# A change to a kernel

A Trainium2 kernel in Tile. Each change is traced through the code before it is run; then its result is given, and at the end why.

## The inputs

From the reference program:

~~~python
D_MODEL = 1024
BATCH = 1
SEQ = 128
DEPTH = 2
DEC_BATCH = 1
DEC_SEQ = 256
PAST_LEN = 128
GRID_W = 64
HEAD_DIM = 64
N_MOD = 9
D_FF = 2816
FFN_RES = 0.5
H_A = 8
NA_ROWS = 8
NA_COLS = 16
NA_KEY_COLS = 2 * NA_COLS
C_B = 512
CONV_W = 3
C_POOL = 512
POOL_WINDOWS = (2, 4, 8, 16)
N_POOL = 4
HQ_D = 8
HKV_D = 2
GQA_GROUP = HQ_D // HKV_D
ROPE_BASE = 10000.0
Q_BLOCK = 128
N_EVEN = (DEPTH + 1) // 2
N_ODD = DEPTH // 2
EVEN_IN = 3 * H_A * HEAD_DIM + 3 * C_B
EVEN_MIX = H_A * HEAD_DIM + C_B
ODD_IN = C_POOL + (HQ_D + 2 * HKV_D) * HEAD_DIM
ODD_MIX = C_POOL + HQ_D * HEAD_DIM
RMS_EPS = 1e-6
NEG_INF = -1e30
kernel_name = "hybrid_diffusion_prefix_trunk_step"
_drawn_inputs = setup_inputs
def setup_inputs(seed: int = 0) -> dict:
    key = jax.random.key(seed)
    ks = jax.random.split(key, 32)
    D = D_MODEL
    def nrm(k, shape, s):
        return jax.random.normal(k, shape, jnp.float32) * s
    return {
        "x_prompt": nrm(ks[0], (BATCH, SEQ, D), 1.0),
        "x_sample": nrm(ks[1], (DEC_BATCH, DEC_SEQ, D), 1.0),
        "cache_a_k": nrm(ks[2], (DEC_BATCH, N_EVEN, H_A, PAST_LEN, HEAD_DIM), 1.0),
        "cache_a_v": nrm(ks[3], (DEC_BATCH, N_EVEN, H_A, PAST_LEN, HEAD_DIM), 1.0),
        "cache_d_k": nrm(ks[4], (DEC_BATCH, N_ODD, HKV_D, PAST_LEN, HEAD_DIM), 1.0),
        "cache_d_v": nrm(ks[5], (DEC_BATCH, N_ODD, HKV_D, PAST_LEN, HEAD_DIM), 1.0),
        "c": nrm(ks[6], (DEC_BATCH, D), 1.0),
        "c_ctx": nrm(ks[7], (D,), 1.0),
        "mod_w": nrm(ks[8], (DEPTH, D, N_MOD * D), 0.5 * D ** -0.5),
        "mod_b": nrm(ks[9], (DEPTH, N_MOD * D), 0.01),
        "norm_w": 1.0 + nrm(ks[10], (DEPTH, 6, D), 0.05),
        "ffn_w1": nrm(ks[11], (DEPTH, 2, D, 2 * D_FF), D ** -0.5),
        "ffn_w2": nrm(ks[12], (DEPTH, 2, D_FF, D), D_FF ** -0.5),
        "ev_w_in": nrm(ks[13], (N_EVEN, D, EVEN_IN), D ** -0.5),
        "ev_rpb": nrm(ks[14], (N_EVEN, H_A, 2 * NA_ROWS - 1, 2 * NA_COLS - 1), 0.1),
        "ev_conv_w": nrm(ks[15], (N_EVEN, CONV_W, C_B), CONV_W ** -0.5),
        "ev_conv_b": nrm(ks[16], (N_EVEN, C_B), 0.01),
        "ev_w_out": nrm(ks[17], (N_EVEN, EVEN_MIX, D), EVEN_MIX ** -0.5),
        "od_w_in": nrm(ks[18], (N_ODD, D, ODD_IN), D ** -0.5),
        "od_pool_w": nrm(ks[19], (N_ODD, N_POOL, C_POOL // N_POOL, C_POOL // N_POOL), (C_POOL // N_POOL) ** -0.5),
        "od_pool_scale": 1.0 + nrm(ks[20], (N_ODD, C_POOL), 0.05),
        "od_q_norm": 1.0 + nrm(ks[21], (N_ODD, HEAD_DIM), 0.05),
        "od_k_norm": 1.0 + nrm(ks[22], (N_ODD, HEAD_DIM), 0.05),
        "od_w_out": nrm(ks[23], (N_ODD, ODD_MIX, D), ODD_MIX ** -0.5),
    }
def setup_inputs(seed=0):
    import zlib
    import numpy as np
    out = dict(_drawn_inputs(seed))
    spreads = {}
    factors = {'cache_a_k': 2.936,
     'cache_d_k': 5.179,
     'cache_d_v': 4.203,
     'mod_b': 2.866,
     'ev_rpb': 8.0,
     'ev_conv_b': 8.0,
     'od_pool_scale': 4.589,
     'od_q_norm': 8.0}
    for name, (base, spread) in spreads.items():
        noise = np.random.default_rng([zlib.crc32(name.encode()), seed]).standard_normal(out[name].shape)
        drawn = base * np.exp(spread * noise) if base else spread * noise
        out[name] = __import__('jax').numpy.asarray(drawn.astype(out[name].dtype))
    for name, factor in factors.items():
        out[name] = (out[name] * factor).astype(out[name].dtype)
    return out
~~~

## The kernel

This version passes the check below. Parts that the changes do not touch are left out, as marked.

~~~python
from contextlib import ExitStack, contextmanager
import numpy as np
import concourse.bacc as bacc
import concourse.bass as bass
import concourse.tile as tile
from concourse import mybir
from concourse.bass_utils import run_bass_kernel_spmd
from concourse.masks import make_identity
F32 = mybir.dt.float32
F32R = mybir.dt.float32r
BF16 = mybir.dt.bfloat16
I32 = mybir.dt.int32
# ... lines 13 to 15 left out
P = 128
D = 1024
KC = D // P
NT = 3
TOK = NT * P
NF = 22
EPS = 1e-6
RS = -0.5
# ... lines 24 to 26 left out
HALF_BUFS = 3
class Trunk:
    def __init__(self, ctx, tc, io):
        self.ctx, self.tc, self.nc, self.io = ctx, tc, tc.nc, io
        nc = self.nc
        pool = lambda name, bufs=1, **kw: ctx.enter_context(tc.tile_pool(name=name, bufs=bufs, **kw))
        self.cp = pool("const")
        self.sp = pool("small", 2)
# ... lines 35 to 60 left out
        nc.vector.tensor_scalar(self.nwT, self.nwT, RS, None, op0=ALU.mult)
        for j in range(6):
            nc.vector.tensor_scalar(self.mbT[:, j, 1, :], self.mbT[:, j, 1, :], 1.0, None, op0=ALU.add)
        self.xh = self.cp.tile([P, KC, TOK], F32R, tag="xh", name="xh")
        self.xl = self.cp.tile([P, KC, TOK], F32R, tag="xl", name="xl")
        self.gates, self.shift, self.scale = {}, {}, {}
    def name(self, s):
        self.uid += 1
        return f"{s}_{self.uid}"
    def psum(self, bank):
        return self.pp.tile([P, 512], F32, tag=f"B{bank}", name=self.name(f"psB{bank}"))
# ... lines 72 to 75 left out
        self.index = {k: i for i, k in enumerate(order)}
        assert len(self.index) == len(order)
        self.loaded = 0
        self.raw = {}
# ... lines 80 to 84 left out
        self.half_alloc = {}
        self.prepped = 0
        self.live = set()
# ... lines 88 to 97 left out
    def load_upto(self, i):
        while self.loaded <= min(i, len(self.order) - 1) and len(self.raw) < RAW_BUFS:
            src, n = self.unit_src(self.order[self.loaded])
            raw = self.wp.tile([P, 2048], F32, tag="raw", name=self.name("raw"), bufs=RAW_BUFS)
# ... lines 102 to 104 left out
    def prep(self, count, defer=False):
        nc = self.nc
        later = []
        for _ in range(count):
            if self.prepped == len(self.half_list):
                break
            ih = self.half_list[self.prepped]
            i, h = ih
            special = ih in self.half_alloc
            self.load_upto(i)
            if i not in self.raw:
                break
            if not special:
                if len(self.live) == HALF_BUFS:
                    break
                self.live.add(ih)
            raw, n = self.raw[i]
            n2 = n // 2
            src = raw[:, h * n2 : (h + 1) * n2]
            if special:
                hi, lo = self.half_alloc.pop(ih)()
            else:
                hi = self.wp.tile([P, 1024], F32R, tag="whi", name=self.name("whi"), bufs=HALF_BUFS)
                lo = self.wp.tile([P, 1024], F32R, tag="wlo", name=self.name("wlo"), bufs=HALF_BUFS)
            hi, lo = hi[:, :n2], lo[:, :n2]
            nc.scalar.copy(hi, src)
            sub = lambda lo=lo, src=src, hi=hi: nc.vector.tensor_tensor(lo, src, hi.bitcast(F32), ALU.subtract)
            if defer:
                later.append(sub)
            else:
                sub()
            self.halves[ih] = (hi, lo)
            if h == 1:
# ... lines 138 to 143 stand in the diff
        self.load_upto(self.top + RAW_BUFS - 1)
        return i
    def half(self, key, h, ahead=HALF_BUFS - 1, hold=False):
        i = self.use(key)
        if self.current is not None:
            self.live.discard(self.current)
        need = self.half_pos[(i, h)] + 1 - self.prepped
        self.prep(max(0, need))
        assert (i, h) in self.halves, (key, h)
        self.prep(max(0, self.half_pos[(i, h)] + 1 + ahead - self.prepped))
        self.current = None if hold else (i, h)
        return self.halves.pop((i, h))
    def release(self, key, h):
        self.live.discard((self.index[key], h))
    def mod_begin(self, r, bank):
        if r % 3 == 2:
            self.mod_aux = self.sp.tile([P, 512], F32, tag="maux", name=self.name("maux"), bufs=1)
            self.nc.gpsimd.dma_start(self.mod_aux, self.io["mod_aux"][r // 3])
    def mod_pe(self, key, bank):
        _, r, u = key
        i = self.use(key)
        self.load_upto(i)
        raw, _ = self.raw.pop(i)
        if u == 0:
            self.mod_begin(r, bank)
            self.mod_ps = self.psum(bank)
        for kk in range(2):
            k = 2 * u + kk
            for g in range(4):
                self.nc.tensor.matmul(
                    self.mod_ps[32 * g : 32 * g + 32, 0:256], self.csT[:, k, :],
# ... lines 175 to 180 stand in the diff
        i = self.index[key]
        def piece(kk, c):
            def run():
                if kk == c == 0:
                    self.use(key)
                    self.load_upto(i)
                    if u == 0:
                        self.mod_begin(r, bank)
                        self.mod_acc = self.cp.tile([P, 2, D], F32, tag="macc", name=self.name("macc"))
                k = 2 * u + kk
                w = self.raw[i][0][:, kk * D : (kk + 1) * D]
                acc, sc = self.mod_acc[:, c, :], self.csT[:, k, c : c + 1]
                if k == 0:
                    nc.vector.tensor_scalar(acc, w, sc, None, op0=ALU.mult)
                else:
                    nc.vector.scalar_tensor_tensor(acc, w, sc, acc, op0=ALU.mult, op1=ALU.add)
                if kk == c == 1:
                    del self.raw[i]
            return run
        def reduce():
            self.mod_ps = self.psum(bank)
            for c in range(2):
                for g in range(4):
                    nc.tensor.matmul(
# ... lines 205 to 220 stand in the diff
            res = self.mod_vec(kind)
            for j in range(2):
                src = tp[:, j * P : (j + 1) * P].rearrange("p (g c) -> p c g", c=32)[:, 0:2, :]
                dst = res.rearrange("p c (g j) -> p c g j", j=2)[:, :, :, j]
                per = lambda v: v.rearrange("p (g j) -> p g j", j=2)[:, :, j].unsqueeze(1).to_broadcast([P, 2, 4])
                nc.vector.tensor_tensor(dst, src, per(self.mbT[:, s, kind, :]), ALU.add)
                if kind == 1:
                    nc.vector.tensor_tensor(dst, dst, per(self.nwT[:, s, :]), ALU.mult)
# ... lines 229 to 235 stand in the diff
                nc.gpsimd.dma_start(scr[c], rows.rearrange("(g c) n -> g c n", c=32)[:, c, :])
            gate = self.cp.tile([P, 2, D], F32, tag="gate", name=self.name("gate"))
            nc.gpsimd.dma_start(
                gate.rearrange("p c d -> p (c d)"),
                scr.rearrange("c g n -> (c g n)").partition_broadcast(P),
            )
            self.gates[s] = gate
    def rstd_of(self, ss, n=1, ss2=None):
# ... lines 244 to 256 left out
        if n == 1:
            nc.vector.scalar_tensor_tensor(a, y, y, v, op0=ALU.mult, op1=ALU.mult)
        else:
            nc.vector.tensor_tensor(a, y, y, ALU.mult)
            nc.vector.tensor_tensor(a, a, v, ALU.mult)
        nc.vector.scalar_tensor_tensor(z, a, 3.0, y, op0=ALU.subtract, op1=ALU.mult)
        return z
# ... lines 264 to 291 stand in the diff
        def squares():
            st["ss"] = self.squares([self.x[:, t, 0:512], self.x[:, t, 512:1024]])
        def rstd():
            st["z"] = self.rstd_of(st["ss"][:, 0:1], ss2=st["ss"][:, 1:2])
        def scale():
            xn = self.cp.tile([P, D], F32, tag="xn", name=self.name("xn"))
            nc.vector.tensor_scalar(xn[:, 0:512], self.x[:, t, 0:512], st["z"], None, op0=ALU.mult)
            nc.scalar.activation(xn[:, 512:], self.x[:, t, 512:], AF.Copy, scale=st["z"])
            return xn
        return squares, rstd, scale
    def transpose_x(self, xn, banks):
        tp = [self.psum(b) for b in banks]
# ... lines 304 to 307 left out
    def evac_steps(self, t, tp, s):
        nc = self.nc
        cond = 0 if t == 0 else 1
        st = {}
        def modulate():
            st["tmp"] = [self.sp.tile([P, 4, P], F32, tag=f"xtmp{q}", name=self.name("xtmp"), bufs=1)
                         for q in range(2)]
            for c in range(4):
                nc.vector.tensor_scalar(
                    st["tmp"][0][:, c, :], tp[0][:, c * P : (c + 1) * P],
                    self.scale[s][:, cond, c : c + 1], self.shift[s][:, cond, c : c + 1],
                    op0=ALU.mult, op1=ALU.add,
                )
                k = 4 + c
                nc.scalar.activation(
# ... lines 323 to 336 stand in the diff
    def order_end(self):
        self.ordered.close()
    def mm3(self, out, ah, al, bh, bl, first, last):
        nc = self.nc
# ... lines 341 to 347 stand in the diff
        chunks = [(k, h) for k in units for h in range(2)]
        for c, al in special.items():
            self.half_alloc[(self.index[chunks[c][0]], chunks[c][1])] = al
        def emit(t, c, w, last):
            wh, wl = w
            ah, al = act(c)
            for h in range(2):
                self.mm3(
# ... lines 356 to 374 stand in the diff
                for c in tail if t else ():
                    emit(t, c, ws[c], c == tail[-1])
                for f in self.post_steps(t, acc[t], s):
                    f()
                dst = self.io["y_prompt"] if t == 0 else self.io["y_sample"][(t - 1) * P : t * P]
                nc.sync.dma_start(dst, self.x[:, t, :])
            return None
        for f in self.post_steps(0, acc[0], s):
            f()
# ... lines 384 to 431 stand in the diff
        tc, nc = self.tc, self.nc
        es = ExitStack()
# ... lines 434 to 439 stand in the diff
        big = lambda: fp.tile([P, 3 * TOK], F32R, tag="g", name=self.name("g"), bufs=14)
        groups = {}
        def g_of(f):
            j = f // 3
            if j not in groups:
                if j < 7:
                    groups[j] = (big(), big())
# ... lines 447 to 452 left out
        def gate_up(f, pg, pu, cols):
            n = cols.stop - cols.start
            gh, gl = g_of(f)
            sil = sil_tile()
            nc.scalar.activation(sil[:, :n], pg[:, :n], AF.Silu)
            gt = fp.tile([P, TOK], F32, tag="gt", name=self.name("gt"), bufs=2)
            nc.vector.tensor_tensor(gt[:, :n], pu[:, :n], sil[:, :n], ALU.mult)
            self.split(gh[:, cols], gl[:, cols], gt[:, :n])
        def mm_half(ps2, w, h, cols):
            n = cols.stop - cols.start
            for gu in range(2):
                for kk in range(4):
                    k = 4 * h + kk
                    c0 = kk * 256 + gu * P
                    self.mm3(ps2[gu][:, :n], w[0][:, c0 : c0 + P], w[1][:, c0 : c0 + P],
                             self.xh[:, k, cols], self.xl[:, k, cols], k == 0, k == KC - 1)
        if s == 0:
            for u in range(3):
                gate_up(u, banks[2 * u], banks[2 * u + 1], slice(0, TOK))
# ... lines 472 to 494 stand in the diff
                    self.mm3(pn[u][:, 0:256], self.xh[:, k, t2], self.xl[:, k, t2], ws[n][0][:, c], ws[n][1][:, c],
                             k == 0, k == KC - 1)
                if h == 1:
                    gn = sil_tile()
                    nc.scalar.activation(gn[:, 0:P], pn[u][:, 0:P], AF.Silu)
                    nc.vector.tensor_tensor(gn[:, 0:P], pn[u][:, P:256], gn[:, 0:P], ALU.mult)
                    return u, gn
                return None
            def fold(u, gn):
                tp = self.psum(4 + u)
                nc.tensor.transpose(tp[:, 0:P], gn[:, 0:P], self.ident)
                gh, gl = g_of(u)
# ... lines 507 to 513 stand in the diff
                    todo.append(run_t2(n))
                    self.release(units[n // 2], n % 2)
# ... lines 516 to 545 stand in the diff
        nc, io = self.nc, self.io
        with self.tc.tile_pool(name="start", bufs=1, reuse_waits="tile") as tp:
            raw0 = {}
            def load(g):
                for v in range(2):
                    raw0[g, v] = tp.tile([P, KC, 256], F32, tag=f"m0_{g}_{v}", name=f"m0_{g}_{v}")
                    nc.sync.dma_start(raw0[g, v], io["mod_first"][g, v])
# ... lines 553 to 557 left out
            for t in range(NT):
                squares, rstd, scale = self.stat_steps(t)
                squares(), rstd()
                ps = self.transpose_x(scale(), (2 * t, 2 * t + 1))
# ... lines 562 to 566 left out
            banks = [self.psum(b) for b in range(6)]
            for g in range(4):
                po = self.psum(7)
                for v in range(2):
                    ps = self.psum(6)
# ... lines 572 to 575 left out
                    rows = self.sp.tile([P, 256], F32, tag="mrow", name=self.name("mrow"), bufs=1)
# ... lines 577 to 580 left out
                    for j in range(2):
                        k = 2 * g + j
                        src = po[:, 4 * v + 2 * j : 4 * v + 2 * j + 2]
# ... lines 584 to 589 left out
                for j in range(2):
                    k = 2 * g + j
                    tmp = self.sp.tile([P, TOK], F32, tag=f"xtmp{j}", name=self.name("xtmp"), bufs=1)
# ... lines 593 to 611 left out
    def softmax(self, mp, src, n, t_scale, neg, dst=None):
# ... lines 613 to 616 left out
        self.nc.scalar.activation(p, src, AF.Exp, bias=neg, scale=t_scale, accum_out=l)
# ... lines 618 to 625 left out
        nc.vector.tensor_reduce(m, src, axis=AX.X, op=ALU.max, negate=True)
# ... lines 627 to 629 left out
    def attention_steps(self, mp, qk, kk, vstat, bias_fn, qscale, mh, ml):
# ... lines 631 to 634 left out
        for n in range(len(items) + depth):
# ... lines 636 to 638 left out
            if n < len(items):
# ... lines 640 to 654 left out
                else:
# ... lines 656 to 658 left out
                    for g in range(2):
                        src = sp[:, g * P : (g + 1) * P]
                        qs = qscale(i, g, 0) if callable(qscale) else qscale
                        probs[n].append(self.softmax(mp, src, 128, qs, self.neg_max(src, qs)))
            m = n - depth
            if m >= 0:
                i, e, t = items[m]
                tp = self.psum(5)
# ... lines 667 to 694 left out
    def mixer(self, s, p1, p2, fill, rest):
        es, ea = ExitStack(), ExitStack()
        pool = lambda e, n: e.enter_context(self.tc.tile_pool(name=f"{n}{s}", bufs=1, reuse_waits="tile"))
        op = pool(es, "mix")
        mh = op.tile([P, 8, TOK], F32R, tag="mh", name=self.name("mh"))
        ml = op.tile([P, 8, TOK], F32R, tag="ml", name=self.name("ml"))
        self.more_pool = lambda e, n: pool(e, n)
        (self.even if s == 1 else self.odd)(p1, fill, rest, pool(ea, "att"), mh, ml)
# ... lines 703 to 711 stand in the diff
        for kk in range(rows):
            k = (2 * key[1] + h) * rows + kk
            for b, (c0, c1) in enumerate(blocks):
# ... lines 715 to 721 stand in the diff
        def early(n):
            k, h = halves[n]
            ws.append(self.half(k, h, ahead=0, hold=True))
            for t in range(2):
                self.moving(ps, k, h, ws[-1], rows, width, t, blocks)
        def late():
            ps[2] = [self.psum(b) for b in banks[2]]
            for n in range(3):
# ... lines 730 to 736 stand in the diff
            for t in range(NT):
                self.moving(ps, k, h, w, rows, width, t, blocks)
        return ps
    def proj_tile(self, key, h, bank, between=None):
        wh, wl = self.half(key, h)
        ps = self.psum(bank)
# ... lines 743 to 750 left out
    def even(self, p1, fill, rest, mp, mh, ml):
        nc, io = self.nc, self.io
# ... lines 753 to 757 left out
        nc.gpsimd.dma_start(kT[:, :, 256:384], io["cache_a_kT"])
        nc.gpsimd.dma_start(cv, io["cache_a_v"])
        nc.gpsimd.dma_start(cw, io["conv"])
        qv = qz.rearrange("p (i e) q -> p i e q", e=2)
# ... lines 762 to 768 stand in the diff
        def evac_q(i, ps):
            nc.vector.tensor_scalar(qz[0:64, 2 * i, :], ps[0:64, :TOK], 0.125, None, op0=ALU.mult)
            nc.scalar.activation(qz[64:128, 2 * i + 1, :], ps[64:128, :TOK], AF.Copy, scale=0.125)
        def evac_k(i, ps):
            nc.scalar.copy(kT[:, i, 0:256], ps[:, 128:384])
            nc.vector.tensor_copy(kT[:, i, 384:512], ps[:, 0:128])
            if i == 3:
                nc.gpsimd.dma_start(io["state_a_k"], kT[:, :, 384:512])
# ... lines 777 to 799 left out
        def get_bias(i, e):
            h = 2 * i + e
            if h < 8 and h not in bias:
                bias[h] = mp.tile([P, 2, 384], F32, tag="bias", name=self.name("bias"), bufs=2)
                nc.gpsimd.dma_start(bias[h], io["rpb"][h])
# ... lines 805 to 809 left out
            lambda i, e, c: (v[:, (1, 2, 0, 0)[c], (2 * i + e) * 64 : (2 * i + e) * 64 + 64] if c != 2
                             else cv[:, (2 * i + e) * 64 : (2 * i + e) * 64 + 64]),
            get_bias, 1.0, lambda i: mh[:, i, :], lambda i: ml[:, i, :],
# ... lines 813 to 818 stand in the diff
                kind, j = EV_TILES[key[1]][h]
                step = None
                if kind in ("xb", "cg", "bg"):
                    step = lambda: next(att, None)
                    step()
                ps = self.proj_tile(key, h, n % 2, step)
                n += 1
                evac[kind](j, ps)
        for _ in att:
            pass
    def odd(self, p1, fill, rest, mp, mh, ml):
        nc, io = self.nc, self.io
# ... lines 831 to 834 left out
        pw = mp.tile([P, 4, P], F32, tag="pw", name="pw")
        psc = mp.tile([P, 4], F32, tag="psc", name="psc")
        pm = mp.tile([P, 4, 640], F32, tag="pm", name="pm")
        qkn = mp.tile([P, 4, 64], F32, tag="qkn", name="qkn")
        un = mp.tile([P, 3, 512], F32, tag="un", name="un")
        nc.gpsimd.memset(kz, 0.0)
        nc.gpsimd.dma_start(qkn.rearrange("p a d -> p (a d)"), io["qk_norm"].partition_broadcast(P))
# ... lines 842 to 861 stand in the diff
            raw = qp.tile([P, 12, 64], F32, tag="qraw", name=self.name("qraw"), bufs=2)
            nc.scalar.copy(raw[:, 0:8, :], pq.rearrange("p (h d) -> p h d", d=64))
            nc.scalar.copy(raw[:, 8:12, :], pkv[:, 0:256].rearrange("p (h d) -> p h d", d=64))
            nc.scalar.copy(v[:, t, :], raw[:, 10:12, :].rearrange("p h d -> p (h d)"))
            r10 = raw[:, 0:10, :]
            sq = qp.tile([P, 10, 64], F32, tag="sq", name=self.name("sq"), bufs=1)
            nc.scalar.activation(sq, r10, AF.Square, scale=0.125)
            ss = mp.tile([P, 10], F32, tag="ss10", name=self.name("ss10"), bufs=2)
            nc.vector.tensor_reduce(ss, sq, axis=AX.X, op=ALU.add)
            z = self.rstd_of(ss, n=10)
            qs[t] = mp.tile([P, 8], F32, tag=f"qs{t}", name=self.name("qs"))
# ... lines 873 to 875 left out
            for a, (h0, h1) in enumerate(((0, 8), (8, 10))):
# ... lines 877 to 885 left out
                for b in range(2):
                    nc.vector.tensor_tensor(wv[:, b], xv[:, 1 - b], sinE[:, b : b + 1, :].to_broadcast([P, n, 32]),
                                            ALU.mult)
                nc.vector.tensor_tensor(x, x, cosE.to_broadcast([P, n, 64]), ALU.mult)
                nc.vector.tensor_tensor(x, x, sq[:, h0:h1, :], ALU.add)
            if t == 0:
                nc.gpsimd.dma_start(io["state_d_k"], raw[:, 8:10, :].rearrange("p h d -> p (h d)"))
# ... lines 893 to 909 stand in the diff
            if n < NT:
                raws[n] = qk_finish(n)
# ... lines 912 to 915 left out
            w = self.half(k, h)
            if n == 0:
                ups[2] = [self.psum(1)]
            for t in range(NT):
                self.moving(ups, k, h, w, 2, 512, t, [(0, 512)])
        qk_transpose(2, raws[2])
        for t in range(NT):
            (nc.scalar.copy if t != 1 else nc.vector.tensor_copy)(un[:, t, :], ups[t][0])
# ... lines 924 to 930 stand in the diff
            nc.tensor.matmul(ps[:, 0:P], un[:, 0, c], pm[:, g, 0:P], start=True, stop=True)
            pl = mp.tile([P, TOK], F32, tag="pl", name=self.name("pl"), bufs=2)
            nc.scalar.copy(pl, ps[:, :TOK])
            yp = self.psum(7)
            nc.tensor.matmul(yp[:, :TOK], pw[:, g, :], pl, start=True, stop=True)
            yc = mp.tile([P, TOK], F32, tag="yc", name=self.name("yc"), bufs=1)
            nc.vector.tensor_scalar(yc, yp[:, :TOK], psc[:, g : g + 1], None, op0=ALU.mult)
            self.split(mh[:, g, :], ml[:, g, :], yc)
        att = self.attention_steps(
# ... lines 940 to 944 left out
            lambda i, e: None, lambda i, e, t: qs[t][:, 2 * i + e : 2 * i + e + 1],
            lambda i: mh[:, 4 + i, :], lambda i: ml[:, 4 + i, :],
        )
# ... lines 948 to 953 stand in the diff
    [("xb", 0), ("cg", 0)], [("bg", 0), ("xb", 1)], [("cg", 1), ("bg", 1)],
    [("xb", 2), ("cg", 2)], [("bg", 2), ("xb", 3)], [("cg", 3), ("bg", 3)],
# ... lines 956 to 968 stand in the diff
        out.insert(first + (j * (last - first)) // max(1, len(extra)) + j, e)
    return out
def plan():
    phases = []
    for s in range(6):
        l, j = divmod(s, 3)
        if j != 1:
            w = 2 * l + j // 2
            b1 = [("w1", w, f) for f in range(22)]
            b2 = [("w2", w, f) for f in range(11)]
        elif l == 0:
            b1 = [("ev_v", i) for i in range(2)] + [("ev_in", i) for i in range(10)]
            b2 = [("ev_out", i) for i in range(4)]
# ... lines 982 to 989 stand in the diff
    return phases, order
def build(ctx, tc, io):
    tr = Trunk(ctx, tc, io)
    phases, order = plan()
# ... lines 994 to 999 stand in the diff
    f = lambda a: np.ascontiguousarray(np.asarray(a))
    a = {}
    a["x_prompt"] = f(i["x_prompt"][0])
    a["x_sample"] = f(i["x_sample"][0])
    cond = np.stack([np.asarray(i["c_ctx"]), np.asarray(i["c"])[0]], axis=-1)
    a["cond"] = f(cond.reshape(KC, P, 2).transpose(1, 0, 2))
# ... lines 1006 to 1034 left out
    rows = list(range(512)) + [512 + h * 64 + d for h in heads for d in range(64)]
# ... lines 1036 to 1054 left out
    pm = np.zeros((4, P, 640), np.float32)
# ... lines 1056 to 1082 left out
    io, feed = {}, {}
    for name, arr in arrays.items():
        io[name] = nc.dram_tensor("in_" + name, arr.shape, F32, kind="ExternalInput").ap()
        feed["in_" + name] = arr
    for name, shape in OUTS.items():
        io[name] = nc.dram_tensor("out_" + name, shape, F32, kind="ExternalOutput").ap()
# ... lines 1089 to 1098 left out
~~~

## The check

Each version is built for the chip and then run in the instruction-level simulator with its race detector on. The run must end, and the outputs must be finite and agree with the reference within bounds. A version can fail by a data race, a semaphore race, a deadlock, NaN or inf, wrong values, a read of memory that it has not written, or a refusal by the build. The simulator fills memory that was never written with NaN and refuses most reads of bytes that still belong to an earlier tile. Tile gives a tile its slot at its first write; tiles of one tag take their slots in the order in which the code first writes them, while other ready work may be reordered; a deadlock over slots is found when the kernel is built.

## Change 1, to the kernel above

~~~diff
--- before.py
+++ after.py
@@ -138,6 +138,9 @@
                 del self.raw[i]
             self.prepped += 1
         return later
+    def spare_half(self):
+        t = self.cp.tile([P, 2, D], F32, tag="macc", name=self.name("macc")).bitcast(F32R)
+        return t[:, 0, :], t[:, 1, :]
     def use(self, key):
         i = self.index[key]
         self.top = max(self.top, i)
@@ -175,6 +178,11 @@
                     raw[:, kk * D + 256 * g : kk * D + 256 * (g + 1)],
                     start=(k == 0), stop=(k == KC - 1),
                 )
+    def mod_unit(self, key, bank):
+        self.mod_pe(key, bank)
+        if key[2] == 3:
+            self.mod_rows(key[1])
+            self.mod_finish(key[1], bank)
     def mod_dve(self, key, bank):
         nc = self.nc
         _, r, u = key
@@ -205,16 +213,31 @@
                         self.mod_ps[32 * g : 32 * g + 32, 0:256], self.ones[:, c, :],
                         self.mod_acc[:, c, 256 * g : 256 * (g + 1)], start=(c == 0), stop=(c == 1),
                     )
+            self.mod_rows(r)
+        def finish():
             self.mod_finish(r, bank)
-        return [piece(kk, c) for kk in range(2) for c in range(2)] + ([reduce] if u == 3 else [])
+        reduce.alone = finish.alone = True
+        return [piece(kk, c) for kk in range(2) for c in range(2)] + ([reduce, finish] if u == 3 else [])
+    def emit_pieces(self, pieces, n):
+        while n > 0 and pieces:
+            alone = hasattr(pieces[0], "alone")
+            pieces.pop(0)()
+            n -= 1
+            if alone or (pieces and hasattr(pieces[0], "alone")):
+                break
     def mod_vec(self, kind):
         return self.sp.tile([P, 2, KC], F32, tag=("shift", "scale")[kind], name=self.name("mv"))
+    def mod_rows(self, r):
+        self.mod_row = self.sp.tile([P, 256], F32, tag="mrow", name=self.name("mrow"), bufs=1)
+        if r % 3 < 2:
+            self.nc.vector.tensor_copy(self.mod_row, self.mod_ps[:, 0:256])
+        else:
+            self.nc.vector.tensor_tensor(self.mod_row, self.mod_ps[:, 0:256], self.mod_aux[:, 0:256], ALU.add)
     def mod_finish(self, r, bank):
         nc = self.nc
         s, kind = divmod(r, 3)
-        rows = self.sp.tile([P, 256], F32, tag="mrow", name=self.name("mrow"), bufs=1)
+        rows = self.mod_row
         if kind < 2:
-            nc.vector.tensor_copy(rows, self.mod_ps[:, 0:256])
             tp = self.psum(bank)
             for j in range(2):
                 nc.tensor.transpose(tp[:, j * P : (j + 1) * P], rows[:, j * P : (j + 1) * P], self.ident)
@@ -229,7 +252,6 @@
             (self.shift if kind == 0 else self.scale)[s] = res
         else:
             half = 1.0 if s in (1, 4) else 0.5
-            nc.vector.tensor_tensor(rows, self.mod_ps[:, 0:256], self.mod_aux[:, 0:256], ALU.add)
             nc.vector.scalar_tensor_tensor(rows, rows, half, self.mod_aux[:, 256:512], op0=ALU.mult, op1=ALU.mult)
             scr = self.dp.tile([2, 4, 256], F32, tag="gscr", name=self.name("gscr"), bufs=2)
             for c in range(2):
@@ -264,28 +286,38 @@
     def squares(self, srcs):
         ss = self.sp.tile([P, 2], F32, tag="ss2", name=self.name("ss2"), bufs=4)
         for h in range(2):
-            junk = self.cp.tile([P, 512], BF16, tag="junk", name=self.name("junk"))
-            self.nc.scalar.activation(junk, srcs[h], AF.Square, scale=1.0 / 32.0, accum_out=ss[:, h : h + 1])
+            self.square(srcs[h], ss[:, h : h + 1])
         return ss
+    def square(self, src, ss):
+        junk = self.cp.tile([P, 512], BF16, tag="junk", name=self.name("junk"))
+        self.nc.scalar.activation(junk, src, AF.Square, scale=1.0 / 32.0, accum_out=ss)
     def post_steps(self, t, acc, s):
+        square, gating, rstd, update = self.post_parts(t, acc, s)
+        def both():
+            square(0), square(1), gating(1), gating(0)
+        return both, rstd, update
+    def post_parts(self, t, acc, s):
         nc = self.nc
         cond = 0 if t == 0 else 1
         gate = self.gates[s]
         st = {}
         cols = [slice(0, 512), slice(512, 1024)]
-        def gating():
-            st["ss"] = self.squares(acc)
-            st["tmp"] = self.cp.tile([P, D], F32, tag="ptmp", name=self.name("ptmp"))
-            for h in (1, 0):
-                nc.vector.scalar_tensor_tensor(st["tmp"][:, cols[h]], acc[h], RS, gate[:, cond, cols[h]],
-                                               op0=ALU.mult, op1=ALU.mult)
+        def square(h):
+            if "ss" not in st:
+                st["ss"] = self.sp.tile([P, 2], F32, tag="ss2", name=self.name("ss2"), bufs=4)
+            self.square(acc[h], st["ss"][:, h : h + 1])
+        def gating(h):
+            if "tmp" not in st:
+                st["tmp"] = self.cp.tile([P, D], F32, tag="ptmp", name=self.name("ptmp"))
+            nc.vector.scalar_tensor_tensor(st["tmp"][:, cols[h]], acc[h], RS, gate[:, cond, cols[h]],
+                                           op0=ALU.mult, op1=ALU.mult)
         def rstd():
             st["z"] = self.rstd_of(st["ss"][:, 0:1], ss2=st["ss"][:, 1:2])
         def update():
             for h in range(2):
                 xs = self.x[:, t, cols[h]]
                 nc.vector.scalar_tensor_tensor(xs, st["tmp"][:, cols[h]], st["z"], xs, op0=ALU.mult, op1=ALU.add)
-        return gating, rstd, update
+        return square, gating, rstd, update
     def stat_steps(self, t):
         nc = self.nc
         st = {}
@@ -323,14 +355,15 @@
                     st["tmp"][1][:, c, :], tp[1][:, c * P : (c + 1) * P], AF.Identity,
                     bias=self.shift[s][:, cond, k : k + 1], scale=self.scale[s][:, cond, k : k + 1],
                 )
-        def split():
-            for q in range(2):
-                self.split(self.xh[:, 4 * q : 4 * q + 4, t * P : (t + 1) * P],
-                           self.xl[:, 4 * q : 4 * q + 4, t * P : (t + 1) * P], st["tmp"][q])
+        def split(*qs, defer=False):
+            return [self.split(self.xh[:, 4 * q : 4 * q + 4, t * P : (t + 1) * P],
+                               self.xl[:, 4 * q : 4 * q + 4, t * P : (t + 1) * P], st["tmp"][q], defer)
+                    for q in qs or range(2)]
         return modulate, split
-    def split(self, hi, lo, src):
+    def split(self, hi, lo, src, defer=False):
         self.nc.scalar.copy(hi, src)
-        self.nc.vector.tensor_tensor(lo, src, hi.bitcast(F32), ALU.subtract)
+        sub = lambda: self.nc.vector.tensor_tensor(lo, src, hi.bitcast(F32), ALU.subtract)
+        return sub if defer else sub()
     def order_begin(self):
         self.ordered = ExitStack()
         self.ordered.enter_context(self.tc.manual_schedule())
@@ -341,7 +374,7 @@
         nc.tensor.matmul(out, ah, bh, start=first, stop=False)
         nc.tensor.matmul(out, ah, bl, start=False, stop=False)
         nc.tensor.matmul(out, al, bh, start=False, stop=last)
-    def down(self, s, keys, nchunk, act, special, nmain):
+    def down(self, s, keys, nchunk, act, special, nmain, pieces):
         nc = self.nc
         acc = [self.acc_banks(t) for t in range(NT)]
         units = [k for k in keys if k[0] != "mod"]
@@ -356,19 +389,18 @@
                     acc[t][h], ah[:, t * P : (t + 1) * P], al[:, t * P : (t + 1) * P],
                     wh[:, h * 512 : (h + 1) * 512], wl[:, h * 512 : (h + 1) * 512], c == 0, last,
                 )
-        pieces = [f for k in keys if k[0] == "mod" for f in self.mod_dve(k, 0)]
+        pieces += [f for k in keys if k[0] == "mod" for f in self.mod_dve(k, 0)]
         for c in range(nmain):
             w = self.half(*chunks[c], ahead=4)
             for t in range(NT):
                 emit(t, c, w, False)
-            n = -(-len(pieces) // max(1, nmain - 3 - c))
-            for f in pieces[:n]:
-                f()
-            pieces = pieces[n:]
+            self.emit_pieces(pieces, -(-len(pieces) // max(1, nmain - 3 - c)))
+        while pieces:
+            self.emit_pieces(pieces, 2)
         tail = list(range(nmain, nchunk))
         ws = {}
         for c in tail:
-            ws[c] = self.half(*chunks[c], ahead=4, hold=True)
+            ws[c] = self.half(*chunks[c], ahead=min(4, nchunk - 1 - c), hold=True)
             emit(0, c, ws[c], c == tail[-1])
         if s == 5:
             for t in range(NT):
@@ -384,48 +416,50 @@
         squares, rstd, scale = self.stat_steps(0)
         squares(), rstd()
         xn = scale()
+        self.prep(1)
         for c in tail:
             emit(1, c, ws[c], c == tail[-1])
         modulate0, split0 = self.evac_steps(0, self.transpose_x(xn, (2, 3)), s + 1)
         order = [c for c in tail if c not in special] + sorted(special)
         for c in order:
             emit(2, c, ws[c], c == order[-1])
-        for c in tail:
             self.release(*chunks[c])
         gating, rstd, update = self.post_steps(1, acc[1], s)
-        gating(), modulate0(), rstd()
+        gating(), modulate0()
         later = self.prep(1, defer=True)
-        update()
+        rstd(), update()
+        squares, rstd, scale = self.stat_steps(1)
+        squares()
         for f in later:
             f()
-        squares, rstd, scale = self.stat_steps(1)
-        squares(), split0(), rstd()
+        later = split0(defer=True)
+        rstd()
         xn1 = scale()
-        def rest(early, late, fill, fill_bank):
+        for f in later:
+            f()
+        self.prep(1)
+        def rest(early, late, fill):
             modulate1, split1 = self.evac_steps(1, self.transpose_x(xn1, (4, 5)), s + 1)
+            for key in fill:
+                self.mod_unit(key, 3)
+            square, gate, rstd, update = self.post_parts(2, acc[2], s)
+            modulate1()
+            gate(1), split1(0), square(0), gate(0), split1(1), square(1)
+            rstd()
             later = self.prep(1, defer=True)
-            gating, rstd, update = self.post_steps(2, acc[2], s)
-            gating(), modulate1(), rstd()
+            update()
             for f in later:
                 f()
-            update()
-            later = self.prep(1, defer=True)
             squares, rstd, scale = self.stat_steps(2)
-            split1(), squares(), rstd()
+            squares(), rstd()
             xn2 = scale()
-            for f in later:
-                f()
-            for key in fill[:2]:
-                self.mod_pe(key, fill_bank)
             early(0)
+            finish = early(1)
             modulate2, split2 = self.evac_steps(2, self.transpose_x(xn2, (4, 5)), s + 1)
-            modulate2(), split2()
-            early(1)
+            modulate2(), split2(0), split2(1)
+            if finish:
+                finish()
             early(2)
-            for key in fill[2:]:
-                self.mod_pe(key, fill_bank)
-            if fill:
-                self.mod_finish(fill[-1][1], fill_bank)
             late()
         return rest
     def ffn(self, s, p1, p2, fill, rest):
@@ -434,6 +468,7 @@
         units = [k for k in p1 if k[0] != "mod"]
         if s == 0:
             done = 3
+            pending = []
             banks = self.start(units[:3])
             self.order_begin()
         fp = es.enter_context(tc.tile_pool(name=f"ffn{s}", bufs=1, reuse_waits="tile"))
@@ -472,23 +507,23 @@
         else:
             done = 2
             ab, t2 = slice(0, 256), slice(256, 384)
-            pab = [[self.psum(b) for b in (2 * u, 2 * u + 1)] if u == 0 else None for u in range(2)]
+            pab = [[self.psum(0), self.psum(1)], None]
             pn = {}
             ws = {}
+            pending = []
             def get(n):
                 u, h = divmod(n, 2)
                 ws[n] = self.half(units[u], h, ahead=0, hold=True)
             def run_ab(n):
                 u, h = divmod(n, 2)
                 if pab[u] is None:
-                    pab[u] = [self.psum(b) for b in (2 * u, 2 * u + 1)]
+                    pab[u] = [self.psum(b) for b in (6 * u, 6 * u + 1)]
                 mm_half(pab[u], ws[n], h, ab)
-                if h == 1:
-                    gate_up(u, *pab[u], ab)
+                return lambda: gate_up(u, *pab[u], ab)
             def run_t2(n):
                 u, h = divmod(n, 2)
                 if h == 0:
-                    pn[u] = self.psum(6 + u)
+                    pn[u] = self.psum((2, 0)[u])
                 for kk in range(4):
                     k = 4 * h + kk
                     c = slice(kk * 256, kk * 256 + 256)
@@ -507,7 +542,7 @@
                 self.split(gh[:, t2], gl[:, t2], tp[:, 0:P])
             def early(n):
                 get(n)
-                run_ab(n)
+                return run_ab(n)
             def late():
                 todo = []
                 for n in range(3):
@@ -516,30 +551,34 @@
                     self.prep(1)
                 fold(*todo[1])
                 get(3)
-                run_ab(3)
-                last = run_t2(3)
+                run_ab(3)()
+                pending.append(run_t2(3))
                 self.release(units[1], 1)
                 self.prep(1)
-                fold(*last)
-            rest(early, late, fill, 6)
+            rest(early, late, fill)
         pieces = []
-        for key in p1[p1.index(units[done]):]:
-            if key[0] == "mod":
-                pieces += self.mod_dve(key, 7)
-                continue
-            bank = 2 * ((NF - 1 - key[2]) % 3)
+        ahead = p1[p1.index(units[done]) + 1 :]
+        for key in units[done:]:
+            on_pe = []
+            while ahead and ahead[0][0] == "mod":
+                k = ahead.pop(0)
+                if k[1] in PE_ROUNDS:
+                    on_pe.append(k)
+                else:
+                    pieces += self.mod_dve(k, 2)
+            ahead = ahead[1:]
+            bank = (0, 4, 6)[(NF - 1 - key[2]) % 3]
             ps2 = [self.psum(bank), self.psum(bank + 1)]
             for h in range(2):
                 mm_half(ps2, self.half(key, h), h, slice(0, TOK))
+                while pending:
+                    fold(*pending.pop())
                 if h == 1:
                     gate_up(key[2], *ps2, slice(0, TOK))
-                n = min(len(pieces), 2)
-                for f in pieces[:n]:
-                    f()
-                pieces = pieces[n:]
-        for f in pieces:
-            f()
-        nxt = self.down(s, p2, NF, g_of, {c: lambda: (big()[:, :1024], big()[:, :1024]) for c in range(15, 19)}, 15)
+                self.emit_pieces(pieces, 2)
+            for k in on_pe:
+                self.mod_unit(k, 3)
+        nxt = self.down(s, p2, NF, g_of, {c: lambda: (big()[:, :1024], big()[:, :1024]) for c in range(15, 20)}, 15, pieces)
         es.close()
         return nxt
     def start(self, units):
@@ -703,9 +742,9 @@
         ea.close()
         tp = pool(es, "tail")
         self.order_begin()
-        part = lambda: tp.tile([P, 1024], F32R, tag="th", name=self.name("th"), bufs=8)
+        part = lambda: tp.tile([P, 1024], F32R, tag="th", name=self.name("th"), bufs=12)
         nxt = self.down(s, p2, 8, lambda c: (mh[:, c, :], ml[:, c, :]),
-                        {c: lambda: (part(), part()) for c in range(3, 7)}, 1)
+                        {c: lambda: (part(), part()) for c in range(2, 8)}, 1, [])
         es.close()
         return nxt
     def moving(self, ps, key, h, w, rows, width, t, blocks):
@@ -715,7 +754,7 @@
                 c = slice(kk * width + c0, kk * width + c1)
                 self.mm3(ps[t][b][:, : c1 - c0], self.xh[:, k, t * P : (t + 1) * P],
                          self.xl[:, k, t * P : (t + 1) * P], w[0][:, c], w[1][:, c], k == 0, k == KC - 1)
-    def moving_first(self, keys, rows, width, blocks, banks, rest, fill, fill_bank):
+    def moving_first(self, keys, rows, width, blocks, banks, rest, fill):
         ps = [[self.psum(b) for b in banks[t]] if t < 2 else None for t in range(NT)]
         halves = [(k, h) for k in keys for h in range(2)]
         ws = []
@@ -730,7 +769,7 @@
                 self.moving(ps, *halves[n], ws[n], rows, width, 2, blocks)
                 self.release(*halves[n])
                 self.prep(1)
-        rest(early, late, fill, fill_bank)
+        rest(early, late, fill)
         self.order_end()
         for k, h in halves[3:]:
             w = self.half(k, h)
@@ -762,7 +801,7 @@
         nc.gpsimd.memset(qv[64:128, :, 0, :], 0.0)
         nc.gpsimd.memset(qv[0:64, :, 1, :], 0.0)
         units = [k for k in p1 if k[0] == "ev_v"]
-        vps = self.moving_first(units, 2, 512, [(0, 512)], [(0,), (1,), (7,)], rest, fill, 6)
+        vps = self.moving_first(units, 2, 512, [(0, 512)], [(0,), (1,), (7,)], rest, fill)
         for t in range(NT):
             (nc.vector.tensor_copy if t != 1 else nc.scalar.copy)(v[:, t, :], vps[t][0])
         nc.gpsimd.dma_start(io["state_a_v"], v[:, 0, :])
@@ -813,6 +852,8 @@
         )
         n = 0
         for key in p1:
+            if key[0] == "mod":
+                self.mod_unit(key, 3 if key[1] in PE_ROUNDS else 7)
             if key[0] != "ev_in":
                 continue
             for h in range(2):
@@ -842,20 +883,17 @@
         nc.gpsimd.dma_start(kz[0:64, 0, 256:384], io["cache_d_kT"][0:64])
         nc.gpsimd.dma_start(kz[64:128, 1, 256:384], io["cache_d_kT"][64:128])
         nc.gpsimd.dma_start(cv, io["cache_d_v"])
-        nc.gpsimd.dma_start(pm, io["pool_m"])
-        nc.gpsimd.dma_start(pw, io["pool_w"])
-        nc.gpsimd.dma_start(psc, io["pool_scale"])
         eq = ExitStack()
         qp = self.more_pool(eq, "qk")
         rope = qp.tile([P, 2, 2, 64], F32, tag="rope", name="rope")
         nc.gpsimd.dma_start(rope, io["rope"])
         tabs = mp.tile([P, 2, 2, 2, 64], F32, tag="tabs", name="tabs")
+        units = [k for k in p1 if k[0] == "od_qkv"]
+        acc = self.moving_first(units, 1, 768, [(0, 512), (512, 768)], [(0, 1), (6, 7), (4, 5)], rest, fill)
         for a in range(2):
             for b in range(2):
                 nc.vector.tensor_tensor(tabs[:, a, :, b, :], rope[:, :, b, :],
                                         qkn[:, 2 * a + b : 2 * a + b + 1, :].to_broadcast([P, 2, 64]), ALU.mult)
-        units = [k for k in p1 if k[0] == "od_qkv"]
-        acc = self.moving_first(units, 1, 768, [(0, 512), (512, 768)], [(0, 1), (2, 3), (6, 7)], rest, fill, 6)
         qs = {}
         def qk_finish(t):
             pq, pkv = acc[t]
@@ -893,17 +931,23 @@
                 nc.gpsimd.dma_start(io["state_d_v"], v[:, 0, :])
             return raw
         def qk_transpose(t, raw):
-            tp = self.psum((0, 2, 6)[t])
+            tp = self.psum((0, 6, 4)[t])
             for i in range(4):
                 nc.tensor.transpose(tp[:, i * P : (i + 1) * P],
                                     raw[:, 2 * i : 2 * i + 2, :].rearrange("p h d -> p (h d)"), self.ident)
             nc.scalar.copy(qT[:, :, t * P : (t + 1) * P], tp.rearrange("p (i q) -> p i q", i=4))
-            tk = self.psum((1, 3, 7)[t])
+            tk = self.psum((1, 7, 5)[t])
             nc.tensor.transpose(tk[:, 0:P], raw[:, 8:10, :].rearrange("p h d -> p (h d)"), self.ident)
             c0 = 384 if t == 0 else (t - 1) * P
             nc.vector.tensor_copy(kz[0:64, 0, c0 : c0 + P], tk[0:64, 0:P])
             nc.vector.tensor_copy(kz[64:128, 1, c0 : c0 + P], tk[64:128, 0:P])
-        ups = [[self.psum(4)], [self.psum(5)], None]
+        nc.gpsimd.dma_start(pm, io["pool_m"])
+        nc.gpsimd.dma_start(pw, io["pool_w"])
+        nc.gpsimd.dma_start(psc, io["pool_scale"])
+        mods = [k for k in p1 if k[0] == "mod"]
+        while mods[0][1] in PE_ROUNDS:
+            self.mod_unit(mods.pop(0), 3)
+        ups = [[self.psum(2)], [self.psum(3)], None]
         uc = [(k, h) for k in p1 if k[0] == "od_uc" for h in range(2)]
         raws = {}
         for n, (k, h) in enumerate(uc):
@@ -924,7 +968,7 @@
         eq.close()
         mp = self.more_pool(eq, "soft")
         def pooling(g):
-            ps = self.psum(g % 2)
+            ps = self.psum(0)
             c = slice(g * P, (g + 1) * P)
             nc.tensor.matmul(ps[:, P:TOK], un[:, 1, c], pm[:, g, P:384], start=True, stop=False)
             nc.tensor.matmul(ps[:, P:TOK], un[:, 2, c], pm[:, g, 384:640], start=False, stop=True)
@@ -948,6 +992,8 @@
         for n, _ in enumerate(att):
             if n % 2 == 0 and n // 2 < 4:
                 pooling(n // 2)
+            if n % 2 == 1 and mods:
+                self.mod_unit(mods.pop(0), 1)
         eq.close()
 EV_TILES = [
     [("q", 0), ("q", 1)], [("q", 2), ("q", 3)], [("k", 0), ("k", 1)], [("k", 2), ("k", 3)],
@@ -956,13 +1002,15 @@
 ]
 EV_COL = {"q": 0, "k": 4, "bg": 12, "cg": 16, "xb": 20}
 MOD_PLAN = [
-    ([(0, 2), (1, 0), (1, 1), (2, 0)], [(2, 1)], []),
-    ([], [], [(1, 2)]),
-    ([(3, 0), (3, 1), (4, 1)], [], [(2, 2)]),
-    ([(3, 2), (5, 0), (5, 1)], [], [(4, 0)]),
-    ([], [], [(4, 2)]),
-    ([], [], [(5, 2)]),
+    ([(0, 2), (1, 0), (1, 1), (2, 0)], 12, None),
+    ([(2, 1)], 4, (1, 2)),
+    ([(3, 0), (3, 1)], 8, (2, 2)),
+    ([(4, 0), (4, 1)], 8, (3, 2)),
+    ([(5, 0), (5, 1)], 8, (4, 2)),
+    ([], 0, (5, 2)),
 ]
+FILL = 3
+PE_ROUNDS = {3 * p[2][0] + p[2][1] for p in MOD_PLAN if p[2]}
 def spread(base, extra, first, last):
     out = list(base)
     for j, e in enumerate(extra):
@@ -982,8 +1030,13 @@
         else:
             b1 = [("od_qkv", i) for i in range(4)] + [("od_uc", i) for i in range(2)]
             b2 = [("od_out", i) for i in range(4)]
-        e1, e2, fill = [[("mod", 3 * a + b, u) for a, b in rs for u in range(4)] for rs in MOD_PLAN[s]]
-        phases.append((spread(b1, e1, 4, len(b1)), spread(b2, e2, 0, 6), fill))
+        rounds, n1, fill = MOD_PLAN[s]
+        ext = [("mod", 3 * a + b, u) for a, b in rounds for u in range(4)]
+        fill = [("mod", 3 * fill[0] + fill[1], u) for u in range(4)] if fill else []
+        b1 = spread(b1, ext[:n1], (4, 6, 6, 6, 6, 6)[s], len(b1))
+        for n, k in enumerate(fill[FILL:]):
+            b1.insert(((0, 3, 0, 0, 3, 0)[s] or 3) + 2 * n, k)
+        phases.append((b1, spread(b2, ext[n1:], 0, 6), fill[:FILL]))
     order = []
     for s, (p1, p2, fill) in enumerate(phases):
         order += p1[:2] + fill + p1[2:] + p2
@@ -994,6 +1047,8 @@
     tr.start_stream(order)
     rest = None
     for s, (p1, p2, fill) in enumerate(phases):
+        if s:
+            tr.half_alloc[tr.index[p1[0]], 1] = tr.spare_half
         rest = (tr.mixer if s % 3 == 1 else tr.ffn)(s, p1, p2, fill, rest)
     tr.order_end()
 def host_arrays(i):
~~~

### Trace

1. Diff inventory, in order.
 - `spare_half`: a `macc` tile in `cp`, viewed as F32R and handed out as hi/lo.
 - `mod_unit`, `mod_rows`, `emit_pieces`, and `reduce`/`finish` marked `alone`: these touch `mod_ps`, `mrow`, `maux` and the bank argument.
 - `square`, `post_parts`, `split(defer)`: tags `junk`, `ss2`, `ptmp`, `xtmp0/1`, and `xh`/`xl`.
 - `down`: takes `pieces`, new look-ahead, reordered releases and preps; `rest` runs fill on bank 3.
 - `ffn`: banks 0,1 then 6,7 for `pab`; 2 then 0 for `pn`; `pending`; mods on banks 2 and 3; main loop on `(0, 4, 6)`; specials 15..19.
 - `mixer`: `th` bufs 8 to 12, specials 2..7.
 - `moving_first`, `even`, `odd`: bank choices changed, mods placed in the loops.
 - `MOD_PLAN`, `FILL`, `plan`, `build`: unit order and registration of `spare_half`.

2. `spare_half`: does it share `macc` with a live accumulator? `build` registers it at the start of iteration s. The previous iteration's `down` already ran `self.prep(1)`, `self.prep(1, defer=True)` and `self.prep(1)` past its own chunks. With the tail fully prepared, the first takes the next `(p1[0], 0)` and the second reaches `(p1[0], 1)` before the entry exists, so an ordinary `whi`/`wlo` pair is used. Live halves are then 20, 21 and the new one; after the releases, at most three. The entry goes stale rather than taking the `macc` slot, provided raws are loaded. `RAW_BUFS` is in left-out lines. Were the entry used, its reads would end in `late`, ahead of any `mod_dve` piece of that phase.

3. Specials in `ffn`: ten `big()` tiles from 14 slots. Chunk 15 is prepared at c=11, when group 0 (chunks 0 to 2) has been read. Chunk 18 is prepared at c=14, needing group 3 (9 to 11), which is done. Chunk 19 is prepared by `half(15)`, after c=14 emitted the last group 4 matmul. Every slot has its last read earlier in program order, so this closes.

4. Mixer specials 2..7: was chunk 2 prepared before `down` registers it? The last p1 `half` looks ahead by 2, to chunks 0 and 1. Chunk 2 is still untouched. `th` needs 6 pairs, 12 slots, which matches. The tail pool plus `mh`/`ml` is 49152 + 24576 = 73728 bytes. The `g` tag of `ffn` alone is 14 × 4608 = 64512 bytes, with more tags beside it, and the attention pool is closed by then; a total cannot be formed.

5. Leftover pieces: could a bank 2 piece run inside `down`? For s=0 the twelve mods land at keys 3,4,6,7,9,10,12,13,15,16,18,19. At key 19 four pieces are drained; key 20 runs `reduce` in h=0 and `finish` in h=1. Nothing is left. For s=2 the eight mods precede units 6,8,...,20, so the last arrives at key 19 and finishes at key 20. None carries over.

6. `rest`: fill u=0..2 runs before `post_parts(2, ...)`. Does this overwrite a gate still needed? The gate is written only in `mod_finish` at u==3, and `fill[:FILL]` stops at u=2. The fourth unit comes at p1 index 3, after the last `gate(...)` read. `mod_ps` stays open on bank 3 through `late`, which uses 2, 0, 4, 5, 6, 7. No overlap there.

7. `gate(1), split1(0), square(0), gate(0), split1(1), square(1)`: both `ss` columns and both `ptmp` halves are written before `rstd()` and `update()`. `split(0)` passes the tuple `(0,)`, which is truthy, so `qs or range(2)` selects q=0. The deferred subtracts of `split0` are emitted before `modulate1` writes new `xtmp` tiles. These orders hold.

8. `late` for s=2. n=0,1 use `pn[0]` on bank 2; n=2 opens `pn[1]` on bank 0, whose previous tile `pab[0][0]` was read by `finish()`. `fold(*todo[1])` has u=0, hence `tp = self.psum(4 + u)` on bank 4, after `modulate2` read the transposes. Then `pending.append(run_t2(3))`: divmod(3, 2) = (1, 1), so h==1 returns `(1, gn)`. Pending therefore holds one entry with u=1.

9. Where does that entry's fold land relative to the main loop's banks? The first key is `units[2]`, f=2. `bank = (0, 4, 6)[(NF - 1 - key[2]) % 3]`: 22-1-2 = 19, 19 % 3 = 1, bank 4. `ps2 = [self.psum(4), self.psum(5)]`.
 - h=0: `mm_half` runs gu=0 into bank 4 and gu=1 into bank 5, k=0..3, with start at k==0 and no stop, because stop needs k == 7.
 - Next, `while pending: fold(*pending.pop())`: u=1, `tp = self.psum(4 + u)` is bank 5, and `nc.tensor.transpose(tp[:, 0:P], ...)` is its first write.
 - h=1: `mm_half` continues k=4..7 into both; only then `gate_up(key[2], *ps2, ...)` reads `ps2[1]`.
 The `fold` line is unchanged by the diff.

10. Can tag `B5` have two slots? `psum` gives a [P,512] F32 tile, 2 KiB per partition, one whole bank; the Trainium skill's PSUM page gives eight banks of 2 KiB per partition. Tags 0 to 7 are all used, so each has one slot. `tp` needs `ps2[1]` released. Its release needs `gate_up`, which needs the h=1 matmuls.

11. Could the scheduler move those matmuls ahead of the transpose? `mixer` calls `order_begin()`, entering `manual_schedule()`, before its `down`; `order_end()` is called only in `moving_first` and at the end of `build`. `ffn` for s=2 closes nothing, so TensorE keeps the written order: h=0 matmuls, transpose into bank 5, h=1 matmuls. The transpose waits for a release that depends on instructions queued behind it. The cycle is closed.

12. Remaining places. For s=0 pending is empty, so that phase avoids the cycle; s=3 and s=5 repeat it. Key 3 would use bank 0, after `fold` read `gn` and `pn[1]` was consumed. In `even`, bank 3 for the fourth fill unit precedes the first attention step; bank 7 for (2,1) lies beside attention banks partly left out. In `odd`, pooling keeps bank 0 while mods take bank 1.

13. Weighing: the bank 5 cycle in phase 2 depends on no timing and needs no unseen line beyond the one-slot count forced by eight banks. Nothing else traced fails first. The forecast is a slot deadlock found while building, at the first pending fold.

Verdict before the run: it deadlocks (chance of passing: 4 in 100).

### Result

The version deadlocked.

~~~text
DeadlockException: Deadlock detected!
Tile raw_865_4770 (needed by I-4771, InstDMACopy from kernel.py::102) is waiting for a slot of tag 'raw' of pool 'weights' (bufs=4); all of that tag's slots are held by raw_804_4408, raw_825_4470, raw_853_4686, raw_859_4750.
Tile psB5_854_4712 (needed by I-4713, InstMatmult from kernel.py::540) is waiting for a slot of tag 'B5' of pool 'psum' (bufs=1); all of that tag's slots are held by psB5_852_4685.
If the tiles on a line above must be live at the same time, raise bufs= for their tag or give some of them another tag.
  line 1144, in kernel: with tile.TileContext(nc) as tc, ExitStack() as ctx:
~~~

## Trying a fix

Steps 9 to 11 found this: `psB5_854_4712` is the pending fold's transpose output, and `psB5_852_4685` is the open `ps2[1]`, unread until `gate_up`. The raw line likely only queues behind it. The u=1 fold needs a bank outside the open pair; bank 1 is idle.

~~~diff
--- before.py
+++ after.py
@@ -537,5 +537,5 @@
                 return None
             def fold(u, gn):
-                tp = self.psum(4 + u)
+                tp = self.psum((4, 1)[u])
                 nc.tensor.transpose(tp[:, 0:P], gn[:, 0:P], self.ident)
                 gh, gl = g_of(u)
~~~

Bank 1 last held `pab[0][1]`, which `finish()` has read, and is next wanted by key 3, after the fold's split has read it. The same line serves phases 2, 3 and 5, and the u=0 fold keeps bank 4. No tile or space is added. The remaining risk is a later slot or value fault that this deadlock hid, above all around attention banks and raw slots in unseen lines. Chance of passing: 85 in 100.

The patched version passed the check.

The run confirms that moving the u=1 fold to bank 1 removes the deadlock, and that no later fault trips the check; the patched version was not run on a chip. The patch cures the fault and gives up no part of the change: the fold stays deferred past the h=0 matmuls. Bank 1 must now be read before f=3 writes it. The shared line serves phases 2, 3 and 5, and no other place needs mending.

## Why change 1 failed

The rule, from the code and the build's slot accounting: a one-slot tag cannot be reopened before its holder's last reader, so nothing which that reader waits for may stand behind the reopening in a fixed queue order. Before the change `4 + u` was the same, but `fold(*last)` ran inside `late`, and f=2 used banks 2 and 3, so bank 5 was free.

On a chip. The build stops while the instructions are being ordered, so no program exists and nothing reaches a chip.

The trace in hindsight. The trace's forecast was right, and by the real cause. Step 9 decided it, with the one-slot count of step 10 and the written order of step 11.

Step 6's list, "`late`, which uses 2, 0, 4, 5, 6, 7", holds only as the union over the phases. In `ffn`, `late` uses banks 2, 0, 4, 6 and 7; bank 5 dropped out there when the u=1 fold moved to `pending`. In `odd`, `late` opens banks 4 and 5, and in `even` bank 7. Bank 3 is untouched in all of them, so the step's finding stands.

Step 3 is wrong in "Chunk 15 is prepared at c=11". At c=11 the halves 11, 12 and 13 are live, which is `HALF_BUFS`, so `prep` breaks at chunk 14. Chunks 14, 15 and 16 are prepared at c=12. Groups 0 and 1 have had their last reads by then, so the step's conclusion stands.

The patched version passes, which settles for that check the doubts of steps 2, 4 and 12 that rested on left-out lines (`RAW_BUFS`, the full space total, attention banks). It also builds and runs the repeats at s=3 and s=5 that step 12 named. No second fault showed.

To carry over. When a change defers a step that opens a PSUM tile into a loop, and renumbers the loop's banks, compute the bank of the deferred tile and of the tiles open at that point. With one slot per tag and a fixed queue order, a match whose release waits for work behind the deferred step is a deadlock.
